# A change to a kernel

A Trainium2 kernel in raw Bass for eight cores. Each change is traced through the code before it is run; then its result is given, and at the end why.

## The inputs

From the reference program:

~~~python
D_MODEL = 1024
BATCH = 16
SEQ = 2048
DEPTH = 1
RET_HEADS = 4
RET_DK = 128
RET_DV = 256
RET_CHUNK = 128
NSA_HEADS = 8
NSA_KV_GROUPS = 2
NSA_GROUP_HEADS = NSA_HEADS // NSA_KV_GROUPS
NSA_DK = 64
CMP_BLOCK = 32
CMP_STRIDE = 16
CMP_HIDDEN = 256
SEL_BLOCK = 64
SEL_TOPK = 8
WINDOW = 512
D_FF = 2816
CONV_W = 3
EPS = 1e-6
NEG = -1e30
FORCE = 1e9
IN_SIZES = (RET_HEADS * RET_DK, RET_HEADS * RET_DK, RET_HEADS * RET_DV, RET_HEADS * RET_DV,
            NSA_HEADS * NSA_DK,
            NSA_KV_GROUPS * NSA_DK, NSA_KV_GROUPS * NSA_DK, NSA_KV_GROUPS * NSA_DK,
            NSA_KV_GROUPS * NSA_DK, NSA_KV_GROUPS * NSA_DK, NSA_KV_GROUPS * NSA_DK,
            3 * NSA_HEADS, D_MODEL, D_MODEL)
N_IN = sum(IN_SIZES)
def setup_inputs(seed: int = 0) -> dict:
    key = jax.random.key(seed)
    ks = jax.random.split(key, 24)
    f32 = jnp.float32
    def nrm(k, shape, fan_in):
        return jax.random.normal(k, shape, f32) * (fan_in ** -0.5)
    def gain(k, shape):
        return 1.0 + 0.01 * jax.random.normal(k, shape, f32)
    L = DEPTH
    return {
        "x": jax.random.normal(ks[0], (BATCH, SEQ, D_MODEL), f32),
        "norm_mix": gain(ks[1], (L, D_MODEL)),
        "w_in": nrm(ks[2], (L, D_MODEL, N_IN), D_MODEL),
        "ret_gn_g": gain(ks[3], (L, RET_HEADS * RET_DV)),
        "cmp_pos_k": 0.02 * jax.random.normal(ks[4], (L, CMP_BLOCK, NSA_DK), f32),
        "cmp_w1_k": nrm(ks[5], (L, CMP_BLOCK * NSA_DK, CMP_HIDDEN), CMP_BLOCK * NSA_DK),
        "cmp_b1_k": 0.01 * jax.random.normal(ks[6], (L, CMP_HIDDEN), f32),
        "cmp_w2_k": nrm(ks[7], (L, CMP_HIDDEN, NSA_DK), CMP_HIDDEN),
        "cmp_pos_v": 0.02 * jax.random.normal(ks[8], (L, CMP_BLOCK, NSA_DK), f32),
        "cmp_w1_v": nrm(ks[9], (L, CMP_BLOCK * NSA_DK, CMP_HIDDEN), CMP_BLOCK * NSA_DK),
        "cmp_b1_v": 0.01 * jax.random.normal(ks[10], (L, CMP_HIDDEN), f32),
        "cmp_w2_v": nrm(ks[11], (L, CMP_HIDDEN, NSA_DK), CMP_HIDDEN),
        "w_ret_o": nrm(ks[12], (L, RET_HEADS * RET_DV, D_MODEL), RET_HEADS * RET_DV),
        "w_nsa_o": nrm(ks[13], (L, NSA_HEADS * NSA_DK, D_MODEL), NSA_HEADS * NSA_DK),
        "w_out": nrm(ks[14], (L, D_MODEL, D_MODEL), D_MODEL),
        "norm_ffn": gain(ks[15], (L, D_MODEL)),
        "w_up": nrm(ks[16], (L, D_MODEL, 2 * D_FF), D_MODEL),
        "conv_w": nrm(ks[17], (L, CONV_W, D_FF), CONV_W),
        "conv_b": 0.01 * jax.random.normal(ks[18], (L, D_FF), f32),
        "w_down": nrm(ks[19], (L, D_FF, D_MODEL), D_FF),
        "norm_final": gain(ks[20], (D_MODEL,)),
    }
~~~

## The kernel

This version passes the check below. Parts that the changes do not touch are left out, as marked.

~~~python
import contextlib
import numpy as np
import ml_dtypes
import concourse.bass as bass
import concourse.mybir as mybir
from concourse.bass_utils import run_bass_kernel_spmd
F32 = mybir.dt.float32
BF16 = mybir.dt.bfloat16
ALU = mybir.AluOpType
AF = mybir.ActivationFunctionType
AXX = mybir.AxisListType.X
S_LEN = 2048
D = 1024
DFF = 2816
NFC = DFF // 128
# ... lines 16 to 19 left out
TT = 256
NSEQ = 2
NTOK = NSEQ * S_LEN
NTL = NTOK // TT
TPS = S_LEN // TT
class Lane:
    def __init__(self, eng, own=None):
# ... lines 27 to 30 left out
    def wait_ge(self, sem, value):
        if value > self.seen.get(sem.name, 0):
            self.seen[sem.name] = value
            self.e.wait_ge(sem, value)
    def settle(self, ins):
        self.n += 1
        ins.then_inc(self.own, 1)
        self.e.wait_ge(self.own, self.n)
def ordinals(order, *kinds):
    out = {}
    for lab in order:
        if lab[0] in kinds:
            out[lab] = len(out) + 1
    return out
def running(order, kinds, of):
    out = [0]
    for lab in order:
        if lab[0] in kinds:
# ... lines 49 to 66 left out
    qaug = np.zeros((2, 4, 4, S_LEN))
# ... lines 68 to 98 left out
class Prog:
# ... lines 100 to 103 left out
    def din(self, name, shape, dt=F32):
        self.in_names.append(name)
        return self.nc.dram_tensor(name, list(shape), dt, kind="ExternalInput").ap()
    def sb(self, name, shape, dt):
        self.uid += 1
        return self.st.enter_context(self.nc.sbuf_tensor(f"s{self.uid}_{name}", list(shape), dt))
    def sem(self, name):
        return self.sst.enter_context(self.nc.semaphore(name))
    def build(self):
# ... lines 113 to 127 left out
        self.w1 = [self.din("w1k", [2048, 256]), self.din("w1v", [2048, 256])]
        self.w2 = [self.din("w2k", [256, 64]), self.din("w2v", [256, 64])]
# ... lines 130 to 136 left out
        self.x1_scr = nc.dram_tensor("x1_scr", [NTOK, D], F32, kind="Internal").ap()
        self.ma_scr = nc.dram_tensor("ma_scr", [128, 8 * NTOK], BF16, kind="Internal").ap()
        self.mav = self.ma_scr.rearrange("p (c n) -> p c n", c=8)
        self.hT_scr = nc.dram_tensor("hT_scr", [128, 8, NTOK], BF16, kind="Internal").ap()
        self.wup_scr = nc.dram_tensor("wup_scr", [NFC, 128, 2048], BF16, kind="Internal").ap()
# ... lines 142 to 146 left out
        self.wgb_scr = nc.dram_tensor("wgb_scr", [128, 8192], BF16, kind="Internal").ap()
        self.wout_scr = nc.dram_tensor("wout_scr", [128, 8192], BF16, kind="Internal").ap()
        self.vs_scr = nc.dram_tensor("vs_scr", [128, NTOK // 128, 130], BF16, kind="Internal").ap()
        self.vw_scr = nc.dram_tensor("vw_scr", [128, NTOK // 128, 130], BF16, kind="Internal").ap()
        with contextlib.ExitStack() as st, contextlib.ExitStack() as sst:
            self.st, self.sst = st, sst
            self.banks = [st.enter_context(nc.psum_tensor(f"psf{i}", [128, 512], F32)) for i in range(7)]
# ... lines 154 to 156 left out
            self.SG = self.sb("SG", [128, NTOK // 128, 24], F32)
# ... lines 158 to 165 left out
            self.CR = [self.AR[:, 16384 + k * 4096:20480 + k * 4096].rearrange("p (g n) -> p g n", g=2) for k in range(2)]
            self.s_load = [self.sem(f"load{j}") for j in range(8)]
            self.s_wf = [self.sem(f"wf{j}") for j in range(22)]
            self.w_c, self.n_load = 36, 53
            self.s_cr, self.s_kc, self.s_w1, self.s_wn = self.sem("cr"), self.sem("kc"), self.sem("w1"), self.sem("wn")
            with contextlib.ExitStack() as st2, nc.psum_tensor("psbA", [128, 1024], BF16) as self.psb:
                self.st = st2
                self.alloc_x(2)
                self.pass_a()
# ... lines 175 to 190 left out
        self.xt = [self.sb(f"xt{i}", [128, D], F32) for i in range(4)]
# ... lines 192 to 197 left out
            lane.wait_ge(self.s_load[j], 16 * ((upto - j + 7) // 8))
    def load_cr(self, eng, s, k):
        for g in range(2):
            src = self.k_scr.rearrange("p k n -> k p n")[k, g * 64:(g + 1) * 64, :]
            src = src[:, s * S_LEN:(s + 1) * S_LEN]
            eng.dma_start(out=self.CR[k][0:64, g, :], in_=src).then_inc(self.s_cr, 16)
            eng.dma_start(out=self.CR[k][64:128, g, :].rearrange("p (t x) -> p t x", t=TPS)[:, :, 0:240],
                          in_=src.rearrange("p (t x) -> p t x", t=TPS)[:, :, 16:256]).then_inc(self.s_cr, 16)
    def hidden(self, eng, bank, k, nch, pairs):
        cr = self.CR[k].rearrange("p g (t q c) -> p g t q c", t=TPS, q=16)
        dst = bank[:, 0:256].rearrange("p (g t c) -> p g t c", g=2, t=TPS)
        for p in pairs:
            w = self.w1s[k][:, p, nch * 128:(nch + 1) * 128]
            q = 2 * (p % 8)
            if p < 8:
                ins = eng.matmul(dst, lhsT=w, rhs=cr[:, :, :, q, :], start=(p == 0), stop=False, skip_group_check=True)
            else:
                eng.matmul(dst[:, :, :, 0:15], lhsT=w, rhs=cr[:, :, :, q, 1:16], start=False, stop=(p == 15), skip_group_check=True)
                ins = eng.matmul(dst[:, :, 0:TPS - 1, 15], lhsT=w, rhs=cr[:, :, 1:TPS, q, 0], start=False, stop=(p == 15), skip_group_check=True)
        return ins
    def pass_a(self):
        nc = self.nc
        ident, psb, banks = self.ident, self.psb, self.banks
        xt, xn, ss, junk, mhalf = self.xt, self.xn, self.ss, self.junk, self.mhalf
        lg = np.log1p(-np.exp2(-5.0 - np.arange(4, dtype=np.float64)))
        decay = [float(np.exp(lg[h] * 128)) for h in range(4)]
        gen = banks[0:3]
# ... lines 225 to 234 left out
        hTs = [self.sb(f"hTA{b}", [128, 8, TT], BF16) for b in range(2)]
# ... lines 236 to 246 left out
        maT = self.sb("maT", [128, 8, TT], BF16)
# ... lines 248 to 250 left out
        on = self.sb("on4", [128, D], F32)
        stt = self.sb("stt", [128, 4, 6], F32)
        mv = self.sb("mv", [128, 4, 4], F32)
        SG = self.SG
        w2 = self.w2s
# ... lines 256 to 258 left out
        hidT = [self.sb(f"hidT{k}", [128, 2, 2, 127], BF16) for k in range(2)]
# ... lines 260 to 265 left out
        order = [("sq", k // 2, k % 2) for k in range(4)]
        halves = [project(t) for t in range(2)]
# ... lines 268 to 273 left out
        for t in range(NTL):
# ... lines 275 to 291 left out
            for i, lab in enumerate(core):
                order.append(lab)
                upto = ((i + 1) * len(fill) + len(core) - 1) // len(core)
                order += fill[n:upto]
# ... lines 296 to 303 stand in the diff
        gen_dve = running(order, GEN, {"q": 1, "g": 1, "ya": 1, "pos": 1})
        ti = ordinals(order, "tr", "rot", "zt")
# ... lines 306 to 310 left out
        s_x = [self.sem(f"r_x{i}") for i in range(4)]
        s_sq, s_rs, s_xn = self.sem("r_sq"), self.sem("r_rs"), self.sem("r_xn")
        s_tr, s_ta, s_td = self.sem("r_tr"), self.sem("r_ta"), self.sem("r_td")
        s_gen, s_ga, s_gd = self.sem("r_gen"), self.sem("r_ga"), self.sem("r_gd")
# ... lines 315 to 320 left out
        s_st, s_h, s_kv = self.sem("r_st"), [self.sem(f"r_h{i}") for i in range(2)], [self.sem(f"r_kv{i}") for i in range(2)]
        def pe_body(eng):
            pe = Lane(eng)
            def gen_bank(lab):
                i = gi[lab]
                if i > 3:
                    pe.wait_ge(s_ga, gen_act[i - 3])
                    pe.wait_ge(s_gd, gen_dve[i - 3])
                return gen[(i - 1) % 3]
# ... lines 330 to 335 left out
            for lab in order:
# ... lines 337 to 406 left out
                elif kind == "pos":
                    k, nch = lab[2], lab[3]
                    bank = gen_bank(lab)
                    pe.wait_ge(self.s_w1, 32)
                    pe.wait_ge(s_pb, 2)
                    for p in range(16):
# ... lines 413 to 427 stand in the diff
                                ins = eng.matmul(bank[g * 64:(g + 1) * 64, 0:127], lhsT=w2[0][:, nch, :], rhs=hidT[0][:, nch, g, :], start=(nch == 0), stop=(nch == 1), skip_group_check=True)
# ... lines 429 to 470 left out
        def act_body(eng):
            act = Lane(eng, s_act)
            for lab in order:
# ... lines 474 to 519 left out
                elif kind == "val":
                    sub = lab[2]
                    act.wait_ge(s_one, 1)
                    act.wait_ge(s_kv[b], 48 * (t // 2))
# ... lines 524 to 540 stand in the diff
                    act.wait_ge(s_R, ki[lab])
                    act.wait_ge(s_po, n + 1)
                    eng.copy(out=Rb[:].rearrange("p h e -> p (h e)"), in_=R[:].rearrange("p h e -> p (h e)")).then_inc(s_Rb, 1)
# ... lines 544 to 703 left out
        def sp_body(eng):
# ... lines 705 to 720 left out
            for lab in order:
# ... lines 722 to 724 left out
                if lab == ("inner", NTL - 1, 0):
                    sp.wait_ge(s_gen, gi[("g", NTL - 1, 1, 1)])
                    self.landed(sp, self.n_load)
                    for b2 in range(2):
                        sp.wait_ge(s_kv[b2], 48 * 4)
                    for k in range(2):
                        eng.dma_start(out=self.w1s[k].rearrange("p q n -> p (q n)"), in_=self.w1_scr[k]).then_inc(self.s_w1, 16)
# ... lines 732 to 737 stand in the diff
                    eng.dma_start(out=xt[k % 4][:], in_=self.x[k * 128:(k + 1) * 128, :]).then_inc(s_x[k % 4], 16)
                elif kind == "tr" and lab[2] == 1:
                    sp.wait_ge(s_ta, tr_act[ti[lab]])
# ... lines 741 to 753 left out
        with nc.Block() as block:
            block.tensor(pe_body)
            block.scalar(act_body)
# ... lines 757 to 764 stand in the diff
        LAT = 0.2
        order, fin, free = [], {}, {"SP": 0.0, "PE": 0.0, "ACT": 0.0, "DVE": 0.0, "POOL": 0.0}
        waiting = []
# ... lines 768 to 804 left out
        def run(main, begin, end):
# ... lines 806 to 808 left out
            while any(s for k in kinds for s in k):
# ... lines 810 to 828 left out
                w, s, _ = pick
                did[w] += s[0][1]
                take(s.pop(0))
        def pairs_of(n):
            pairs = self.pairs[n]
# ... lines 834 to 840 stand in the diff
                masked = j == i or (sel == 0 and i >= 4 and j == i - 4)
# ... lines 842 to 868 left out
        def group(name, pieces, us, follow, engine, ev, ev_us, more=()):
            out = []
            for i in range(pieces):
                lab = name + (i,)
                last = i == pieces - 1
                others = [(ev, engine, ev_us, [lab])] + list(more) if last else []
                out.append((lab, us, follow if i == 0 else [], (name, ev), others))
            return out
# ... lines 877 to 897 left out
        def epilogue(n):
# ... lines 899 to 905 left out
            for cc in range(0, 8, 2):
                e += group(("no", n, cc), 1, 0.87, [("otrev", n, 0), ("otrev", n, 1), ("gbev", n, cc)], "DVE", ("noev", n, cc), 0.69,
                           [(("merge", n, cc), "POOL", 1.17, [("noev", n, cc)])])
            for sub in range(2):
# ... lines 910 to 922 stand in the diff
        for n in range(NTL):
            waiting.append((("ldm", n), "SP", 0.0, [("wo", n - 1, 1, 1, 1)] if n >= 1 else []))
            for sub in range(2):
                waiting.append((("ldx", n, sub), "SP", 0.0, [("woev", n - 1, sub, 0), ("woev", n - 1, sub, 1)] if n >= 1 else []))
            if n >= 1 and n + 1 < NTL:
                waiting.append((("ldq", n + 1), "SP", 0.0, [("A",) + p for p in self.pairs[n - 1]]))
# ... lines 929 to 939 stand in the diff
        return order
    def pass_b(self):
        nc = self.nc
        ident, SG, KCM, VCO = self.ident, self.SG, self.KCM, self.VCO
        wnq, wno = self.wnq, self.wno
        scb, gen, acc = self.banks[0:3], self.banks[3:6], [self.banks[6], self.bank7]
# ... lines 946 to 948 left out
        AROW = (slice(96, 100), slice(32, 36))
        KST = [[self.KV0[:, g * S_LEN:(g + 1) * S_LEN] for g in range(2)], [self.sb(f"KST1{g}", [128, S_LEN], BF16) for g in range(2)]]
        KWT = [[self.KV0[:, (2 + g) * S_LEN:(3 + g) * S_LEN] for g in range(2)], [self.sb(f"KWT1{g}", [128, S_LEN], BF16) for g in range(2)]]
        VS1 = [self.sb(f"VS1{s}", [128, 16, 2, 65], BF16) for s in range(NSEQ)]
        VW1 = [self.sb(f"VW1{s}", [128, 16, 2, 65], BF16) for s in range(NSEQ)]
# ... lines 954 to 960 stand in the diff
        far = self.sb("far", [128, 128], BF16)
        impB = self.sb("impB", [128, 512], BF16)
        hTs = [self.sb(f"hTB_{b}", [128, 8, TT], BF16) for b in range(3)]
        QTs = [[self.sb(f"QT{b}{g}", [128, 4, TT], BF16) for g in range(2)] for b in range(2)]
        maT = self.sb("maTN", [128, 8, TT], BF16)
# ... lines 966 to 971 left out
        rdc = [self.sb(f"rdc{i}", [128, 16], F32) for i in range(2)]
# ... lines 973 to 978 left out
        qaug = self.cd["c_qaug"].rearrange("a (r t) -> a r t", r=4)
        self.pairs = []
# ... lines 981 to 987 stand in the diff
            self.pairs.append(out)
        order = self.b_order()
        pi = ordinals(order, "A")
        xi = ordinals(order, "X")
        vi = ordinals(order, "C")
# ... lines 993 to 999 stand in the diff
                if lab[-1] == 0:
                    gs[lab[:-1]] = len(gs) + 1
# ... lines 1002 to 1009 stand in the diff
        noi = ordinals(order, "noev")
# ... lines 1011 to 1014 left out
        last_pair = {n: max(pi[("A",) + p] for p in self.pairs[n]) for n in range(NTL)}
        s_act, s_dve = self.sem("a_act"), self.sem("a_dve")
        s_c, s_zero = self.sem("a_c"), self.sem("a_zero")
        s_h = [self.sem(f"a_h{i}") for i in range(3)]
        s_x = [self.sem(f"a_x{i}") for i in range(2)]
        s_m, s_wb = self.sem("a_m"), self.sem("a_wb")
        s_ks = [self.sem(f"a_ks{i}") for i in range(NSEQ)]
        s_qa = [self.sem(f"a_qa{i}") for i in range(2)]
        s_gen, s_ga, s_gd = self.sem("a_gen"), self.sem("a_ga"), self.sem("a_gd")
        s_cm, s_ct = self.sem("a_cm"), self.sem("a_ct")
        s_sc, s_exp, s_mask, s_pv = self.sem("a_sc"), self.sem("a_exp"), self.sem("a_mask"), self.sem("a_pv")
        s_fin, s_add, s_nso, s_mer = self.sem("a_fin"), self.sem("a_add"), self.sem("a_nso"), self.sem("a_mer")
        s_o = [self.sem(f"a_o{i}") for i in range(2)]
        def pe_body(eng):
            pe = Lane(eng)
            def gen_bank(g):
                i = gs[g]
                if i > 3:
                    was = g_list[i - 4]
                    ev = self.qev(*was[1:]) if was[0] == "q" else (reader[was[0]],) + was[1:]
                    if ev in ga:
                        pe.wait_ge(s_ga, ga[ev])
                    else:
# ... lines 1038 to 1044 stand in the diff
                        pe.wait_ge(s_ga, ga[ev])
                    else:
                        pe.wait_ge(s_gd, gd[ev])
            pe.wait_ge(s_zero, 1)
            for lab in order:
                kind, n = lab[0], lab[1]
                b = n % 2
                g_id = lab[:-1]
                if kind == "q":
# ... lines 1054 to 1060 stand in the diff
                    if dr == 1:
                        ins.then_inc(s_gen, 1)
                elif kind == "gb":
                    cc, dc = lab[2], lab[3]
                    bank = gen_bank(g_id)
                    pe.wait_ge(s_wb, 16)
                    for kc in range(8):
# ... lines 1068 to 1105 stand in the diff
                    pe.wait_ge(s_cm, cmi[("c_mask", n, sub)])
                    src = cpe[sub]
# ... lines 1108 to 1112 left out
                elif kind == "c_selT":
                    sub = lab[2]
                    bank = gen_bank(g_id)
                    pe.wait_ge(s_ct, cti[("c_top", n, sub)])
# ... lines 1117 to 1123 stand in the diff
                    pe.wait_ge(s_ks[s], 16 * 12)
                    pe.wait_ge(s_gd, gd[("c_sel", n, sub)])
                    pe.wait_ge(s_exp, p - 3)
                    eng.matmul(scb[(p - 1) % 3][:, :].rearrange("p (r t) -> p r t", r=4), lhsT=KT[0:KD[g], j * 128:(j + 1) * 128],
# ... lines 1128 to 1134 stand in the diff
                    V1 = (VS1 if sel else VW1)[s]
                    if j == j0:
# ... lines 1137 to 1169 left out
        def act_body(eng):
            act = Lane(eng, s_act)
            for lab in order:
# ... lines 1173 to 1179 stand in the diff
                        act.wait_ge(s_gen, ge[("c_pi", n - 1, sub)])
                        act.wait_ge(s_gen, ge[("c_po", n - 1, sub)])
                    eng.activation(out=cpe[sub][0:nb, g, :], in_=gen[(gs[src] - 1) % 3][0:nb, :], func=AF.Exp, scale=0.125).then_inc(s_ga, 1)
                elif kind == "qea":
                    rr = lab[2]
                    src = ("q", n, rr)
                    bank = gen[(gs[src] - 1) % 3]
                    act.wait_ge(s_gen, ge[src])
                    if n >= 2:
# ... lines 1189 to 1212 stand in the diff
                    act.wait_ge(s_gen, ge[src])
                    act.wait_ge(s_gd, gd[at_noi[m - 2]] if m > 2 else 0)
                    eng.activation(out=sgb[(m - 1) % 2][:], in_=gen[(gs[src] - 1) % 3][:, :], func=AF.Tanh, scale=0.5).then_inc(s_ga, 1)
# ... lines 1216 to 1220 left out
        def dve_body(eng):
# ... lines 1222 to 1232 left out
            for lab in order:
                kind, n = lab[0], lab[1]
                b = n % 2
                if kind == "qev":
# ... lines 1237 to 1240 left out
                    if n >= 2:
                        dve.wait_ge(s_sc, last_pair[n - 2])
                    for g in range(2):
                        ins = eng.tensor_copy(out=QTs[b][g][QROW[g], 2 * rr:2 * rr + 2, :], in_=bank[QROW[g], :].rearrange("p (a n) -> p a n", a=2))
# ... lines 1245 to 1251 stand in the diff
                    for g in range(2):
                        dve.wait_ge(s_ga, ga[("c_exp", n, sub, g)])
                    eng.tensor_tensor(out=pe3, in0=pe3, in1=cmask[0:nb, i * 128:(i + 1) * 128].unsqueeze(1).to_broadcast([nb, 8, 128]), op=ALU.mult).then_inc(s_cm, 1)
                elif kind == "c_imp":
# ... lines 1256 to 1264 left out
                    eng.tensor_tensor(out=it8[sub][:], in0=bank3[:, :, 1:33], in1=rdc[sub][:, 0:8].unsqueeze(2).to_broadcast([128, 8, 32]), op=ALU.mult).then_inc(s_gd, 1)
                elif kind == "c_o":
# ... lines 1267 to 1280 stand in the diff
                        dve.wait_ge(s_gen, ge[("c_selT", n - 1, sub)])
# ... lines 1282 to 1289 left out
                elif kind == "c_sel":
# ... lines 1291 to 1293 left out
                    for g in range(2):
                        ins = eng.tensor_copy(out=QTs[b][g][SROW[g], :, sub * 128:(sub + 1) * 128], in_=gen[(gs[src] - 1) % 3][SROW[g], 0:128].unsqueeze(1).to_broadcast([32, 4, 128]))
# ... lines 1296 to 1302 stand in the diff
                    pt3 = pt[:].rearrange("p (r t) -> p r t", r=4)
                    keep = caus if j == i else far
# ... lines 1305 to 1318 stand in the diff
                    sub = lab[2]
# ... lines 1320 to 1330 left out
                    eng.scalar_tensor_tensor(out=tmb[(m - 1) % 2][:], in0=sgb[(gbi[("gbev", n, cc)] - 1) % 2][:], scalar=1.0, in1=gen[(gs[src] - 1) % 3][:, :],
                                             op0=ALU.add, op1=ALU.mult).then_inc(s_gd, 1)
# ... lines 1333 to 1340 left out
        def pool_body(eng):
            pool = Lane(eng)
            for lab in order:
# ... lines 1344 to 1359 left out
                elif kind == "merge":
# ... lines 1361 to 1367 stand in the diff
            def load_keys(s, g, KT, d):
                src = self.k_scr.rearrange("p k n -> k p n")[d, g * 64:(g + 1) * 64, :]
                eng.dma_start(out=KT[s][g][QROW[g], :], in_=src[:, s * S_LEN:(s + 1) * S_LEN]).then_inc(s_ks[s], 16)
                eng.dma_start(out=KT[s][g][AROW[g], :], in_=self.cd["c_kaug"]).then_inc(s_ks[s], 16)
                if KT is KST:
# ... lines 1373 to 1437 stand in the diff
            block.tensor(pe_body)
# ... lines 1439 to 1442 left out
    def pass_f(self):
        nc = self.nc
        ident, psb, banks = self.ident, self.psb, self.banks
        xt, xn, ss, junk = self.xt, self.xn, self.ss, self.junk
        mhalf = self.mhalf
        wupB = self.sb("wupB", [128, 6, 2048], BF16)
        wups = self.wups + [wupB[:, i, :] for i in range(6)]
# ... lines 1450 to 1456 left out
        hTs = [self.sb(f"hTF{b}", [128, 8, TT], BF16) for b in range(2)]
# ... lines 1458 to 1462 left out
        order = [("sq", 0, 0), ("sq", 0, 1), ("xn", 0, 0), ("tr", 0, 0), ("xn", 0, 1), ("tr", 0, 1)]
# ... lines 1464 to 1489 left out
        for lab in order:
# ... lines 1491 to 1496 left out
        for lab in order:
# ... lines 1498 to 1510 left out
        s_x = [self.sem(f"f_x{i}") for i in range(4)]
# ... lines 1512 to 1514 left out
        s_o = [self.sem(f"f_o{i}") for i in range(2)]
# ... lines 1516 to 1639 left out
        def sp_body(eng):
            sp = Lane(eng)
            for k in range(2):
                eng.dma_start(out=xt[k][:], in_=self.x1_scr[k * 128:(k + 1) * 128, :]).then_inc(s_x[k], 16)
# ... lines 1644 to 1650 stand in the diff
                f1 = min(NFC, 4 * i + 4)
# ... lines 1652 to 1716 left out
~~~

## The check

Each version is built for the chip and then run in the instruction-level simulator with its race detector on. The run must end, and the outputs must be finite and agree with the reference within bounds. A version can fail by a data race, a semaphore race, a deadlock, NaN or inf, wrong values, a read of memory that it has not written, or a refusal by the build. The simulator fills memory that was never written with NaN and refuses most reads of bytes that still belong to an earlier tile.

## Change 1, to the kernel above

~~~diff
--- before.py
+++ after.py
@@ -296,8 +296,10 @@
                 n = max(n, upto)
         t = NTL - 1
         order += [("pos", t, k, nch) for k in range(2) for nch in range(2)]
-        order += [("rot", t, 1)] + [("ya", t, cc) for cc in range(4)]
-        order += [("hid", t, k, nch) for k in range(2) for nch in range(2)] + [("cmp", t, 0), ("cmp", t, 1)]
+        for s in range(NSEQ):
+            order += [("hid", t, s, k, nch) for k in range(2) for nch in range(2)] + [("cmp", t, s, k) for k in range(2)]
+            if s == 0:
+                order += [("rot", t, 1)] + [("ya", t, cc) for cc in range(4)]
         GEN = ("q", "k", "v", "g", "ga", "key", "val", "ya", "pos", "hid", "cmp")
         gi = ordinals(order, *GEN)
         gen_act = running(order, GEN, {"q": 1, "k": 1, "v": 1, "g": 1, "ga": 1, "key": 1, "val": 1, "hid": 1, "cmp": 1})
@@ -413,15 +415,15 @@
                         ins = eng.matmul(bank[:, 0:2], lhsT=self.w1s[k][:, p, nch * 128:(nch + 1) * 128], rhs=posb[k][:, 2 * p:2 * p + 2], start=(p == 0), stop=(p == 15))
                     ins.then_inc(s_gen, 1)
                 elif kind == "hid":
-                    k, nch = lab[2], lab[3]
+                    s, k, nch = lab[2:]
                     bank = gen_bank(lab)
-                    pe.wait_ge(self.s_cr, 128)
+                    pe.wait_ge(self.s_cr, 64 * (2 * s + k + 1))
                     self.hidden(eng, bank, k, nch, range(16)).then_inc(s_gen, 1)
                 elif kind == "cmp":
-                    k = lab[2]
+                    s, k = lab[2:]
                     bank = gen_bank(lab)
                     self.landed(pe, self.w_c + 4)
-                    pe.wait_ge(s_ga, gen_act[gi[("hid", t, k, 1)]])
+                    pe.wait_ge(s_ga, gen_act[gi[("hid", t, s, k, 1)]])
                     for g in range(2):
                         for nch in range(2):
                             if k == 0:
@@ -524,17 +526,19 @@
                     eng.copy(out=vst[b][:, :, sub, :, 0:64], in_=bank[:, 0:256].rearrange("p (w g d) -> p w g d", w=2, g=2))
                     eng.activation(out=SG[:, 2 * t + sub, :], in_=bank[:, 256:280], func=AF.Sigmoid).then_inc(s_ga, 1)
                 elif kind == "hid":
-                    k, nch = lab[2], lab[3]
+                    s, k, nch = lab[2:]
                     act.wait_ge(s_gd, gen_dve[gi[("pos", t, k, 1)]])
+                    if s == 1:
+                        act.wait_ge(s_gen, gi[("cmp", t, 0, k)])
                     eng.activation(out=hidT[k][:, nch, :, :], in_=bank[:, 0:256].rearrange("p (g c) -> p g c", g=2)[:, :, 0:127], func=AF.Gelu_apprx_tanh, bias=self.cb1[k][:, nch:nch + 1]).then_inc(s_ga, 1)
                 elif kind == "cmp":
-                    k = lab[2]
+                    s, k = lab[2:]
                     act.wait_ge(self.s_kc, 128)
                     for g in range(2):
                         if k == 0:
-                            ins = eng.copy(out=self.KCM[0][g][g * 64:(g + 1) * 64, 0:127], in_=bank[g * 64:(g + 1) * 64, 0:127])
+                            ins = eng.copy(out=self.KCM[s][g][g * 64:(g + 1) * 64, 0:127], in_=bank[g * 64:(g + 1) * 64, 0:127])
                         else:
-                            ins = eng.copy(out=self.VCO[0][g][0:127, 0:64], in_=bank[0:127, g * 64:(g + 1) * 64])
+                            ins = eng.copy(out=self.VCO[s][g][0:127, 0:64], in_=bank[0:127, g * 64:(g + 1) * 64])
                     ins.then_inc(s_ga, 1)
                 elif kind == "kv" and lab[3] == 1:
                     n = 2 * t + lab[2]
@@ -732,6 +736,12 @@
                         self.load_cr(eng, 0, k)
                     eng.dma_start(out=self.AR[:, 0:4096], in_=self.wnq_scr).then_inc(self.s_wn, 16)
                     eng.dma_start(out=self.AR[:, 4096:8192], in_=self.wno_scr).then_inc(self.s_wn, 16)
+                elif lab in (("hid", NTL - 1, 0, 1, 0), ("rot", NTL - 1, 1)):
+                    k = 0 if kind == "hid" else 1
+                    sp.wait_ge(s_gen, gi[("hid", NTL - 1, 0, k, 1)])
+                    for b2 in range(2):
+                        sp.wait_ge(s_kv[b2], 48 * (NTL // 2))
+                    self.load_cr(eng, 1, k)
                 if kind == "sq" and t >= 2:
                     k = 2 * t + lab[2]
                     sp.wait_ge(s_xn, k - 3)
@@ -757,8 +767,11 @@
             block.vector(dve_body)
             block.gpsimd(pool_body)
             block.sync(sp_body)
+    def at(self, n, sub):
+        s, i = ((1, 15 - n), (0, n))[sub]
+        return s, i, 16 * s + i
     def qev(self, n, rr):
-        return ("qea" if n == 0 or (n - 1) % TPS < 4 else "qev", n, rr)
+        return ("qea" if rr == 0 else "qev", n, rr)
     def b_order(self):
         LA = 3
         SLACK = 0.3
@@ -834,7 +847,7 @@
             a, c = [], []
             for p in pairs:
                 _, sub, g, sel, j = p
-                i = 2 * (n % TPS) + sub
+                i = self.at(n, sub)[1]
                 m = len(self.plist)
                 self.plist.append(p)
                 j0 = 0 if sel else max(0, i - 4)
@@ -910,13 +923,6 @@
                 for half in range(2):
                     e += group(("wo", n, sub, half), 2, 0.86, [("merge", n, 6)], "DVE", ("woev", n, sub, half), 0.69)
             return [gb, e]
-        def compress():
-            out = []
-            for k in range(2):
-                for nch in range(2):
-                    out += group(("hid", 1, k, nch), 2, 0.85, [], "ACT", ("hidev", 1, k, nch), 1.6)
-                out += group(("cmp", 1, k), 1, 0.5, [("hidev", 1, k, 0), ("hidev", 1, k, 1)], "ACT", ("cmpev", 1, k), 0.6)
-            return out
         self.plist, self.dlist = [], []
         order += [("ldh", 0), ("ldq", 0), ("ldh", 1), ("ldq", 1)]
         run([], prologue(0), [])
@@ -929,11 +935,8 @@
             if n + 2 < NTL:
                 waiting.append((("ldh", n + 2), "SP", 0.0, [("gb", n - 1, 6, 1), ("q", n - 1, 1, 1)] if n >= 1 else []))
             begin, end = prologue(n + 1) if n + 1 < NTL else [], epilogue(n - 1) if n else []
-            if n == 3:
-                end.append(compress())
-                waiting.append((("ldw", 8), "SP", 0.0, [("hid", 1, 1, 1, 1)]))
-            if n == TPS:
-                waiting.append((("ldw", 12), "SP", 0.0, [("A",) + p for p in self.pairs[TPS - 1]]))
+            if 4 <= n < 8:
+                waiting.append((("ldw", n), "SP", 0.0, []))
             run(pairs_of(n), begin, end)
         run([], [], epilogue(NTL - 1))
         settle_others(1e9)
@@ -954,7 +957,6 @@
         wgb = self.sb("wgb", [128, 8, D], BF16)
         wout = self.sb("wout", [128, 8, D], BF16)
         w2 = self.w2s
-        hidT = self.sb("hidT", [128, 2, 2, 127], BF16)
         xt = [self.sb(f"xt{i}", [128, D], F32) for i in range(2)]
         cmask = self.sb("cmask", [128, 2048], BF16)
         caus = self.sb("caus", [128, 128], BF16)
@@ -981,7 +983,7 @@
         for n in range(NTL):
             out = []
             for sub in range(2):
-                i = 2 * (n % TPS) + sub
+                i = self.at(n, sub)[1]
                 for g in range(2):
                     out += [(n, sub, g, 0, j) for j in range(max(0, i - 4), i + 1)]
                     out += [(n, sub, g, 1, j) for j in range(0, i + 1)]
@@ -993,7 +995,7 @@
         di = ordinals(order, "D")
         si = ordinals(order, "S")
         mi = ordinals(order, "B")
-        GEN = {"q": 2, "gb": 2, "wo": 2, "hid": 2, "cmp": 1, "no": 1, "otr": 1, "c_score": 1, "c_pi": 1, "c_po": 1, "c_selT": 1}
+        GEN = {"q": 2, "gb": 2, "wo": 2, "no": 1, "otr": 1, "c_score": 1, "c_pi": 1, "c_po": 1, "c_selT": 1}
         gs, ge = {}, {}
         for lab in order:
             if lab[0] in GEN:
@@ -1002,8 +1004,8 @@
                 if lab[-1] == GEN[lab[0]] - 1:
                     ge[lab[:-1]] = len(ge) + 1
         g_list = list(gs)
-        reader = {"c_score": "c_exp", "c_pi": "c_imp", "c_po": "c_o", "c_selT": "c_sel", "gb": "gbev", "no": "noev", "wo": "woev", "otr": "otrev", "hid": "hidev", "cmp": "cmpev"}
-        ga = ordinals(order, "c_exp", "qea", "gbev", "hidev", "cmpev")
+        reader = {"c_score": "c_exp", "c_pi": "c_imp", "c_po": "c_o", "c_selT": "c_sel", "gb": "gbev", "no": "noev", "wo": "woev", "otr": "otrev"}
+        ga = ordinals(order, "c_exp", "qea", "gbev")
         gd = ordinals(order, "qev", "c_imp", "c_o", "c_sel", "noev", "woev", "otrev")
         cmi = ordinals(order, "c_mask")
         cti = ordinals(order, "c_top")
@@ -1038,7 +1040,7 @@
                         pe.wait_ge(s_gd, gd[ev])
                 return gen[(i - 1) % 3]
             def q_ready(n):
-                pe.wait_ge(s_qa[n % 2], 32 * (n // 2 + 1))
+                pe.wait_ge(s_qa[n % 2], 64 * (n // 2 + 1))
                 for rr in range(2):
                     ev = self.qev(n, rr)
                     if ev in ga:
@@ -1054,7 +1056,7 @@
                     rr, dr = lab[2], lab[3]
                     bank = gen_bank(g_id)
                     pe.wait_ge(self.s_wn, 32)
-                    pe.wait_ge(s_h[n % 3], 16 * (n // 3 + 1))
+                    pe.wait_ge(s_h[n % 3], 32 * (n // 3 + 1))
                     for kc in range(8):
                         ins = eng.matmul(bank[:, dr * TT:(dr + 1) * TT], lhsT=wnq[:, kc, 2 * rr + dr, :, :].rearrange("p g d -> p (g d)"), rhs=hTs[n % 3][:, kc, :],
                                          start=(kc == 0), stop=(kc == 7))
@@ -1068,38 +1070,17 @@
                         ins = eng.matmul(bank[:, dc * TT:(dc + 1) * TT], lhsT=wgb[:, kc, (cc + dc) * 128:(cc + dc + 1) * 128], rhs=hTs[n % 3][:, kc, :], start=(kc == 0), stop=(kc == 7))
                     if dc == 1:
                         ins.then_inc(s_gen, 1)
-                elif kind == "hid":
-                    k, nch, piece = lab[2:]
-                    bank = gen_bank(g_id)
-                    pe.wait_ge(self.s_cr, 256)
-                    ins = self.hidden(eng, bank, k, nch, range(8 * piece, 8 * piece + 8))
-                    if piece == 1:
-                        ins.then_inc(s_gen, 1)
-                elif kind == "cmp":
-                    k = lab[2]
-                    bank = gen_bank(g_id)
-                    pe.wait_ge(s_ga, ga[("hidev", 1, k, 1)])
-                    for g in range(2):
-                        for nch in range(2):
-                            if k == 0:
-                                ins = eng.matmul(bank[g * 64:(g + 1) * 64, 0:127], lhsT=w2[0][:, nch, :], rhs=hidT[:, nch, g, :], start=(nch == 0), stop=(nch == 1), skip_group_check=True)
-                            else:
-                                ins = eng.matmul(bank[0:127, g * 64:(g + 1) * 64], lhsT=hidT[:, nch, g, :], rhs=w2[1][:, nch, :], start=(nch == 0), stop=(nch == 1), skip_group_check=True)
-                    ins.then_inc(s_gen, 1)
                 elif kind == "c_score":
                     sub, g = lab[2], lab[3]
-                    s, i = n // TPS, 2 * (n % TPS) + sub
+                    s, i, _ = self.at(n, sub)
                     nb = min(127, 8 * i + 8)
                     bank = gen_bank(g_id)
                     q_ready(n)
-                    if s == 1:
-                        pe.wait_ge(s_ga, ga[("cmpev", 1, 0)])
-                        pe.wait_ge(s_ga, ga[("cmpev", 1, 1)])
                     eng.matmul(bank[0:nb, :].rearrange("p (r t) -> p r t", r=4), lhsT=KCM[s][g][0:KD[g], 0:nb],
                                rhs=QTs[b][g][0:KD[g], :, sub * 128:(sub + 1) * 128], start=True, stop=True).then_inc(s_gen, 1)
                 elif kind in ("c_pi", "c_po"):
                     sub = lab[2]
-                    s, i = n // TPS, 2 * (n % TPS) + sub
+                    s, i, _ = self.at(n, sub)
                     nb = min(127, 8 * i + 8)
                     c0, c1 = (64, 97) if kind == "c_pi" else (0, 64)
                     bank = gen_bank(g_id)
@@ -1117,7 +1098,7 @@
                     eng.matmul(bank[0:96, 0:128], lhsT=SELB[sub][:, :], rhs=ident[:, :], start=True, stop=True).then_inc(s_gen, 1)
                 elif kind == "A":
                     _, _, sub, g, sel, j = lab
-                    s = n // TPS
+                    s = self.at(n, sub)[0]
                     p = pi[lab]
                     KT = (KST if sel else KWT)[s][g]
                     q_ready(n)
@@ -1128,7 +1109,7 @@
                                rhs=QTs[b][g][0:KD[g], :, sub * 128:(sub + 1) * 128], start=True, stop=True).then_inc(s_sc, 1)
                 elif kind == "C":
                     _, _, sub, g, sel, j = lab
-                    s, i = n // TPS, 2 * (n % TPS) + sub
+                    s, i, _ = self.at(n, sub)
                     j0 = 0 if sel else max(0, i - 4)
                     p = vi[lab]
                     d = di[("D",) + lab[1:5]]
@@ -1173,7 +1154,7 @@
                 kind, n = lab[0], lab[1]
                 if kind == "c_exp":
                     sub, g = lab[2], lab[3]
-                    nb = min(127, 8 * (2 * (n % TPS) + sub) + 8)
+                    nb = min(127, 8 * self.at(n, sub)[1] + 8)
                     src = ("c_score",) + lab[1:]
                     act.wait_ge(s_gen, ge[src])
                     if n >= 1:
@@ -1189,24 +1170,6 @@
                         act.wait_ge(s_sc, last_pair[n - 2])
                     for g in range(2):
                         ins = eng.copy(out=QTs[n % 2][g][QROW[g], 2 * rr:2 * rr + 2, :], in_=bank[QROW[g], :].rearrange("p (a n) -> p a n", a=2))
-                    ins.then_inc(s_ga, 1)
-                elif kind == "hidev":
-                    k, nch = lab[2], lab[3]
-                    src = ("hid",) + lab[1:]
-                    act.wait_ge(s_gen, ge[src])
-                    if k == 1:
-                        act.wait_ge(s_gen, ge[("cmp", 1, 0)])
-                    eng.activation(out=hidT[:, nch, :, :], in_=gen[(gs[src] - 1) % 3][:, 0:256].rearrange("p (g c) -> p g c", g=2)[:, :, 0:127], func=AF.Gelu_apprx_tanh, bias=self.cb1[k][:, nch:nch + 1]).then_inc(s_ga, 1)
-                elif kind == "cmpev":
-                    k = lab[2]
-                    src = ("cmp",) + lab[1:]
-                    bank = gen[(gs[src] - 1) % 3]
-                    act.wait_ge(s_gen, ge[src])
-                    for g in range(2):
-                        if k == 0:
-                            ins = eng.copy(out=KCM[1][g][g * 64:(g + 1) * 64, 0:127], in_=bank[g * 64:(g + 1) * 64, 0:127])
-                        else:
-                            ins = eng.copy(out=VCO[1][g][0:127, 0:64], in_=bank[0:127, g * 64:(g + 1) * 64])
                     ins.then_inc(s_ga, 1)
                 elif kind == "gbev":
                     src, m = ("gb",) + lab[1:], gbi[lab]
@@ -1245,7 +1208,7 @@
                     ins.then_inc(s_gd, 1)
                 elif kind == "c_mask":
                     sub = lab[2]
-                    i = 2 * (n % TPS) + sub
+                    i = self.at(n, sub)[1]
                     nb = min(127, 8 * i + 8)
                     pe3 = cpe[sub][0:nb, :, :].rearrange("p g (r t) -> p (g r) t", r=4)
                     dve.wait_ge(s_c, 64)
@@ -1267,14 +1230,14 @@
                     sub = lab[2]
                     src = ("c_po",) + lab[1:]
                     bank3 = gen[(gs[src] - 1) % 3][:, :].rearrange("p (h d) -> p h d", h=8)
-                    dve.settle(eng.tensor_tensor(out=rdc[sub][:, 8:16], in0=SG[:, 2 * n + sub, 0:8], in1=rdc[sub][:, 0:8], op=ALU.mult))
+                    dve.settle(eng.tensor_tensor(out=rdc[sub][:, 8:16], in0=SG[:, self.at(n, sub)[2], 0:8], in1=rdc[sub][:, 0:8], op=ALU.mult))
                     dve.wait_ge(s_gen, ge[src])
                     if n >= 2:
                         dve.wait_ge(s_nso, nsi[("nso", n - 2, sub)])
                     eng.tensor_tensor(out=ONSs[b][sub][:], in0=bank3, in1=rdc[sub][:, 8:16].unsqueeze(2).to_broadcast([128, 8, 64]), op=ALU.mult).then_inc(s_gd, 1)
                 elif kind == "c_top":
                     sub = lab[2]
-                    i = 2 * (n % TPS) + sub
+                    i = self.at(n, sub)[1]
                     im, sb_ = imps[sub], SELB[sub]
                     dve.wait_ge(s_gd, gd[("c_imp", n, sub)])
                     if n >= 1:
@@ -1296,7 +1259,7 @@
                     ins.then_inc(s_gd, 1)
                 elif kind == "B":
                     _, _, sub, g, sel, j = lab
-                    i = 2 * (n % TPS) + sub
+                    i = self.at(n, sub)[1]
                     p = xi[("X",) + lab[1:]]
                     pt = pe_[(p - 1) % 6]
                     dve.wait_ge(s_exp, p)
@@ -1305,14 +1268,14 @@
                     eng.tensor_tensor(out=pt3, in0=pt3, in1=keep[:].unsqueeze(1).to_broadcast([128, 4, 128]), op=ALU.mult).then_inc(s_mask, 1)
                 elif kind == "D":
                     _, _, sub, g, sel = lab
-                    i = 2 * (n % TPS) + sub
+                    i = self.at(n, sub)[1]
                     d = di[lab]
                     goff = (8 if sel else 16) + g * 4
                     rd = rdd[(d - 1) % 4]
                     psv3 = acc[(d - 1) % 2][:, 0:260].rearrange("p (r c) -> p r c", r=4)
                     dve.wait_ge(s_pv, vi[("C", n, sub, g, sel, i)])
                     dve.settle(eng.reciprocal(out=rd[:], in_=psv3[:, :, 64]))
-                    dve.settle(eng.tensor_tensor(out=rd[:], in0=rd[:], in1=SG[:, 2 * n + sub, goff:goff + 4], op=ALU.mult))
+                    dve.settle(eng.tensor_tensor(out=rd[:], in0=rd[:], in1=SG[:, self.at(n, sub)[2], goff:goff + 4], op=ALU.mult))
                     dve.wait_ge(s_add, d - 2)
                     eng.tensor_tensor(out=ft[(d - 1) % 2][:], in0=psv3[:, :, 0:64], in1=rd[:].unsqueeze(2).to_broadcast([128, 4, 64]), op=ALU.mult).then_inc(s_fin, 1)
                 elif kind == "otrev":
@@ -1361,7 +1324,7 @@
                     cc = lab[2]
                     m = noi[("noev", n, cc)]
                     pool.wait_ge(s_gd, gd[("noev", n, cc)])
-                    pool.wait_ge(s_m, 16 * (n + 1))
+                    pool.wait_ge(s_m, 32 * (n + 1))
                     eng.tensor_tensor(out=maT[:, cc:cc + 2, :], in0=tmb[(m - 1) % 2][:].rearrange("p (a n) -> p a n", a=2), in1=maT[:, cc:cc + 2, :], op=ALU.add).then_inc(s_mer, 1)
         def sp_body(eng):
             sp = Lane(eng)
@@ -1373,65 +1336,59 @@
                     eng.dma_start(out=KT[s][g][SROW[g], :], in_=self.cd["c_ehot"]).then_inc(s_ks[s], 16)
             def load_values(s, V, scr):
                 eng.dma_start(out=V[s][:].rearrange("p k g d -> p k (g d)"), in_=scr[:, s * 16:(s + 1) * 16, :]).then_inc(s_ks[s], 16)
-            eng.dma_start(out=hTs[0][:], in_=self.hT_scr[:, :, 0:TT]).then_inc(s_h[0], 16)
+            def halves(dst, scr, n, sem):
+                for sub in range(2):
+                    c0 = self.at(n, sub)[2] * 128
+                    eng.dma_start(out=dst[:, :, sub * 128:(sub + 1) * 128], in_=scr[:, :, c0:c0 + 128]).then_inc(sem, 16)
+            def positions(n):
+                for sub in range(2):
+                    c0 = self.at(n, sub)[1] * 128
+                    for g in range(2):
+                        eng.dma_start(out=QTs[n % 2][g][AROW[g], :, sub * 128:(sub + 1) * 128], in_=qaug[g * 4:(g + 1) * 4, :, c0:c0 + 128]).then_inc(s_qa[n % 2], 16)
+            halves(hTs[0], self.hT_scr, 0, s_h[0])
             sp.wait_ge(s_zero, 1)
-            for g in range(2):
-                eng.dma_start(out=QTs[0][g][AROW[g], :, :], in_=qaug[g * 4:(g + 1) * 4, :, 0:TT]).then_inc(s_qa[0], 16)
+            positions(0)
             eng.dma_start(out=cmask[0:127, :], in_=self.cd["c_cmask"]).then_inc(s_c, 16)
             for dst, src in ((caus, "c_caus"), (far, "c_far"), (impB, "c_impB")):
                 eng.dma_start(out=dst[:], in_=self.cd[src]).then_inc(s_c, 16)
-            for g in range(2):
-                load_keys(0, g, KWT, 3)
-                load_keys(0, g, KST, 2)
-            load_values(0, VW1, self.vw_scr)
-            load_values(0, VS1, self.vs_scr)
-            eng.dma_start(out=hTs[1][:], in_=self.hT_scr[:, :, TT:2 * TT]).then_inc(s_h[1], 16)
+            for s in (1, 0):
+                for g in range(2):
+                    load_keys(s, g, KWT, 3)
+                    load_keys(s, g, KST, 2)
+                load_values(s, VW1, self.vw_scr)
+                load_values(s, VS1, self.vs_scr)
+            halves(hTs[1], self.hT_scr, 1, s_h[1])
+            eng.dma_start(out=wgb[:].rearrange("p k n -> p (k n)"), in_=self.wgb_scr).then_inc(s_wb, 16)
+            eng.dma_start(out=wout[:].rearrange("p k n -> p (k n)"), in_=self.wout_scr).then_inc(s_wb, 16)
             for lab in order:
                 kind, n = lab[0], lab[1]
-                b = n % 2
-                if lab == ("ldx", 0, 0):
-                    eng.dma_start(out=wgb[:].rearrange("p k n -> p (k n)"), in_=self.wgb_scr).then_inc(s_wb, 16)
-                    eng.dma_start(out=wout[:].rearrange("p k n -> p (k n)"), in_=self.wout_scr).then_inc(s_wb, 16)
-                elif lab in (("ldx", 1, 0), ("ldx", 1, 1)):
-                    self.load_cr(eng, 1, lab[2])
-                elif kind == "ldx" and n in (3, 4):
-                    load_keys(1, lab[2], (KWT, KST)[n - 3], 6 - n)
-                elif lab == ("ldx", 5, 0):
-                    load_values(1, VW1, self.vw_scr)
-                elif lab == ("ldx", 5, 1):
-                    load_values(1, VS1, self.vs_scr)
                 if kind == "ldw":
-                    if n == 8:
-                        sp.wait_ge(s_gen, ge[("hid", 1, 1, 1)])
-                    else:
-                        sp.wait_ge(s_sc, last_pair[TPS - 1])
-                    for fc in range(n - (8 if n == 8 else 4), n, 2):
-                        for f in (fc, fc + 1):
-                            eng.dma_start(out=self.wups[f], in_=self.wup_scr[f]).then_inc(self.s_wf[f], 16)
-                if kind == "ldx":
-                    k = 2 * n + lab[2]
-                    sp.wait_ge(s_o[k % 2], 16 * (k // 2))
-                    eng.dma_start(out=xt[k % 2][:], in_=self.x[k * 128:(k + 1) * 128, :]).then_inc(s_x[k % 2], 16)
+                    for f in (2 * n - 8, 2 * n - 7):
+                        eng.dma_start(out=self.wups[f], in_=self.wup_scr[f]).then_inc(self.s_wf[f], 16)
+                elif kind == "ldx":
+                    sub = lab[2]
+                    r0 = self.at(n, sub)[2] * 128
+                    sp.wait_ge(s_o[sub], 16 * n)
+                    eng.dma_start(out=xt[sub][:], in_=self.x[r0:r0 + 128, :]).then_inc(s_x[sub], 16)
                 elif kind == "ldm":
                     if n >= 1:
                         sp.wait_ge(s_gen, ge[("wo", n - 1, 1, 1)])
-                    eng.dma_start(out=maT[:], in_=self.mav[:, :, n * TT:(n + 1) * TT]).then_inc(s_m, 16)
+                    halves(maT, self.mav, n, s_m)
                 elif kind == "ldh" and n >= 2:
                     if n >= 3:
                         sp.wait_ge(s_gen, ge[("gb", n - 3, 6)])
                         sp.wait_ge(s_gen, ge[("q", n - 3, 1)])
-                    eng.dma_start(out=hTs[n % 3][:], in_=self.hT_scr[:, :, n * TT:(n + 1) * TT]).then_inc(s_h[n % 3], 16)
+                    halves(hTs[n % 3], self.hT_scr, n, s_h[n % 3])
                 elif kind == "ldq" and n >= 1:
-                    pos0 = (n % TPS) * TT
                     if n >= 2:
                         sp.wait_ge(s_sc, last_pair[n - 2])
-                    for g in range(2):
-                        eng.dma_start(out=QTs[b][g][AROW[g], :, :], in_=qaug[g * 4:(g + 1) * 4, :, pos0:pos0 + TT]).then_inc(s_qa[b], 16)
+                    positions(n)
                 elif kind == "woev":
-                    k = 2 * n + lab[2]
-                    if gd[lab] == max(gd[("woev", n, lab[2], h)] for h in range(2)):
+                    sub = lab[2]
+                    r0 = self.at(n, sub)[2] * 128
+                    if gd[lab] == max(gd[("woev", n, sub, h)] for h in range(2)):
                         sp.wait_ge(s_gd, gd[lab])
-                        eng.dma_start(out=self.x1_scr[k * 128:(k + 1) * 128, :], in_=xt[k % 2][:]).then_inc(s_o[k % 2], 16)
+                        eng.dma_start(out=self.x1_scr[r0:r0 + 128, :], in_=xt[sub][:]).then_inc(s_o[sub], 16)
             for k in range(2):
                 sp.wait_ge(s_o[k], 16 * NTL)
         with nc.Block() as block:
@@ -1644,7 +1601,7 @@
             eng.dma_start(out=gff[:], in_=self.g_ffn_row).then_inc(s_g, 16)
             for dst, src in ((cw, self.convw), (cb, self.convb), (gfin, self.g_fin)):
                 eng.dma_start(out=dst[:], in_=src).then_inc(s_c, 16)
-            for fc in range(12, NFC):
+            for fc in range(8, NFC):
                 eng.dma_start(out=wups[fc], in_=self.wup_scr[fc]).then_inc(self.s_wf[fc], 16)
             wd = self.wdn_scr.rearrange("(f p) n -> p f n", p=128)
             for i in range(6):
~~~

### Trace

1. Hunks in order.
   - Pass A order: `hid` and `cmp` labels gain `s`. Sequence 1's compression joins the tail, and `rot`/`ya` move after sequence 0's.
   - PE `hid`/`cmp`: new `s_cr` thresholds.
   - ACT `hid`/`cmp`: a `hidT` reuse wait; targets become `KCM[s]`, `VCO[s]`.
   - SP pass A: two new `load_cr(eng, 1, k)`.
   - `at(n, sub)`: sub 0 is sequence 1, block 15-n; sub 1 is sequence 0, block n. `qev` now splits by `rr`.
   - `b_order`: `compress` goes; `ldw` labels come at n=4..7.
   - Pass B: `hidT`, `hid`, `cmp` and their evictions go. Indices go through `at`. `s_qa`, `s_h`, `s_m` thresholds double.
   - Pass B SP: loads split into halves; all keys and values load up front.
   - Pass F: loads start at `wups[8]`.

2. Label shapes. `s, k, nch = lab[2:]` fits `("hid", t, s, k, nch)`, and `s, k = lab[2:]` fits `("cmp", t, s, k)`. `gi`, `gen_act` and `gen_dve` are rebuilt from the new order. The bank rotation `gen[(i - 1) % 3]` waits on counts from that same order, so the move of `rot` and `ya` shifts both sides together.

3. Can `CR[k]` be overwritten while read? SP runs `sp.wait_ge(s_gen, gi[("hid", NTL - 1, 0, k, 1)])` first. That increment sits on the last matmul of the last read of `CR[k]` for sequence 0, and matmuls complete in program order. The wait for the source data covers all sixteen tiles: 48 × 8 = 384 on each `s_kv`, eight tiles per parity with three DMAs each. The issuing lines of the last kv stores are left out.

4. Deadlock at the tail? At label `("hid",15,0,1,0)` SP waits for `hid(0,0,1)`, which needs only `s_cr` 64, already issued at `inner`. At `rot` it waits for `hid(0,1,1)`, needing 128, also issued. PE's `hid(1,0,·)` wants 192 and `hid(1,1,·)` wants 256, and both loads precede any later SP work. No printed wait points backward.

5. `s_cr` arithmetic. One `load_cr` is 2 groups × 2 DMAs × 16 = 64, so thresholds are 64, 128, 192, 256. Can different increments meet 64? Loads k=0 and k=1 are issued in one loop (`w1s[0]`, `CR[0]`, `w1s[1]`, `CR[1]`) on one semaphore. The Trainium skill's DMA page says two DMAs in flight on one semaphore can fill each other's count, and that completion is not FIFO per issuing engine. On the chip this is a real hazard unless something else orders the loads. The old wait of 128 covered everything.

6. How exposed is it in the simulator? PE first passes `pe.wait_ge(self.s_w1, 32)`, whose second DMA is issued after load k=0, then runs four `pos` groups of 16 matmuls. The loads start back at `inner`, so roughly 1 MB per k has time to land. For 192, load (1,0) is issued after `hid(0,0,1)`, and load (1,1) only after the whole k=1 hidden computation, 48 matmuls of up to 256 columns. Before the wait come `cmp`, `rot` and four `ya`. So k=0 is ahead by several microseconds.
   The same structure occurs at `pe.wait_ge(s_wb, 16)` with `wgb` and `wout` issued back to back on `s_wb`, and that version passes the detector. This is evidence about the detector, not an ordering. The doubt stays open.

7. `hidT[k]` reuse: ACT for s=1 waits on `gi[("cmp", t, 0, k)]`, so PE has finished reading. PE's `cmp` then waits on `gen_act[gi[("hid", t, s, k, 1)]]`. `KCM[1]`/`VCO[1]` writes sit behind `s_kc` 128. What those eight loads cover is left out. Pass B's removed `cmpev` waits are replaced by pass A finishing first.

8. `at` by hand: n=0 gives (1,15,31) and (0,0,0); n=7 gives (1,8,24) and (0,7,7); n=15 gives (1,0,16) and (0,15,15). Every block 0..31 occurs once, so `x1_scr` rows are written once. `SG[:, at[2], ...]` matches the 32 blocks pass A fills as `2 * t + sub`.
   `nb` is 127 for i=15 and 8 for i=0, and `c_exp`, `c_mask`, `c_score`, `c_pi` and `c_po` agree on it.

9. Counts in pass B. `positions` issues 2 subs × 2 groups × 16 = 64, matching `64 * (n // 2 + 1)`. `halves` gives 32 per tile, matching `s_h` and `s_m`. Are successive uses separated? `ldh` waits for `gb` and `q` of n-3, `ldm` for `wo` of n-1, and `ldq` for `last_pair[n - 2]`; each of those follows consumption of the previous load. `xt[sub]` with `s_o[sub]` at 16n equals the old `k % 2`, `k // 2` form.

10. Keys: each s gets two groups × (KWT 2 + KST 3) plus two values = 12 DMAs, matching `s_ks[s]` 192. All follow `s_zero`. Where `KST1`/`KWT1` gap rows are zeroed is left out, but the old sequence 1 loads had no other zeroing wait in SP either.

11. `qev`: `qea` for rr=0 and `qev` for rr=1. `q_ready` and `gen_bank` look the name up in `ga` or `gd`. ACT and DVE write different `2 * rr` head slices, and both wait on `last_pair[n - 2]` for n ≥ 2. No new sharing.

12. `ldw` at n=4..7 loads f = 0..7 with no wait. The old load of 0..7 waited only for the last `hid`, so it overlays `CR`/`w1s`, whose readers are now all in pass A. f = 8..11 waited for the end of sequence 0's keys; that sequence now runs to the last tile, and pass F loads them from 8. Each `s_wf[f]` still receives 16 once.

13. Ranking. No count mismatch, stale read or cycle emerges. The riskiest new access is the PE read of `CR[k]` after `s_cr` 64 or 192. Issue gaps and the intervening PE work separate the loads in time, but no line strictly closes it. The forecast is a pass, with a semaphore race as the chief alternative.

Verdict before the run: it passes the check (chance of passing: 62 in 100).

### Result

The version failed with a semaphore race.

~~~text
SemaphoreRace: PE (I-7308) waits for semaphore $130 cr >= 192, which can be met by SP (I-10726) (incremented it to 144), SP (I-10727) (incremented it to 160), SP (I-10728) (incremented it to 176), SP (I-10729) (incremented it to 192) and also by SP (I-10731) (incremented it to 208), SP (I-10732) (incremented it to 224), SP (I-10733) (incremented it to 240), SP (I-10734) (incremented it to 256): on hardware the wait may pass after either.
~~~

## Trying a fix

Steps 5 and 6 found this fault. PE's `cr >= 192` counts load (1,0), which SP raised from 144 to 192; load (1,1), 208 to 256, follows without a wait for that load. SP must wait before it. The 64 wait and `s_wb` 16 are partial counts too; 128 and 32 cover both pairs.

~~~diff
--- before.py
+++ after.py
@@ -418,5 +418,5 @@
                     s, k, nch = lab[2:]
                     bank = gen_bank(lab)
-                    pe.wait_ge(self.s_cr, 64 * (2 * s + k + 1))
+                    pe.wait_ge(self.s_cr, max(128, 64 * (2 * s + k + 1)))
                     self.hidden(eng, bank, k, nch, range(16)).then_inc(s_gen, 1)
                 elif kind == "cmp":
@@ -740,4 +740,5 @@
                     k = 0 if kind == "hid" else 1
                     sp.wait_ge(s_gen, gi[("hid", NTL - 1, 0, k, 1)])
+                    sp.wait_ge(self.s_cr, 128 + 64 * k)
                     for b2 in range(2):
                         sp.wait_ge(s_kv[b2], 48 * (NTL // 2))
@@ -1066,5 +1067,5 @@
                     cc, dc = lab[2], lab[3]
                     bank = gen_bank(g_id)
-                    pe.wait_ge(s_wb, 16)
+                    pe.wait_ge(s_wb, 32)
                     for kc in range(8):
                         ins = eng.matmul(bank[:, dc * TT:(dc + 1) * TT], lhsT=wgb[:, kc, (cc + dc) * 128:(cc + dc + 1) * 128], rhs=hTs[n % 3][:, kc, :], start=(kc == 0), stop=(kc == 7))
~~~

Load (1,1) is now issued only after `s_cr` has reached 192, so its increments follow every one that PE's wait counts. Sequence 0 waits for both of its loads at 128, and sequence 1's loads come after those reads. All awaited DMAs are issued earlier, so no cycle arises, and no semaphore is added. The remaining risk is a second fault elsewhere in the large change, in lines left out, that this race hid. Chance of passing: 80 in 100.

The patched version passed the check.

The run confirms the patch as a whole, not on a chip, and no hunk alone. It cures the fault. `hid` (0, 0, 0) now also waits for load (0, 1), the first `gb` for `wout`, and SP for load (1, 0) before load (1, 1), so those overlaps are given up. The forecast's "sequence 1's loads come after those reads" is too wide: load (1, 0) follows `hid` (0, 0, 1) and may precede the reads of `CR[1]`.

## Why change 1 failed

A count on a shared semaphore does not say which load supplied it. An increment that a wait does not count is safe when it is ordered after the wait or after the increments that the wait counted. The rest comes from the Trainium skill's DMA page: the engines of a DMA finish independently.

On a chip the result could be wrong: PE could read `CR[0]` with some of sequence 0's keys still in it (not run). On `s_cr` the original kernel waited for the full total of the loads issued so far, so no later increment could stand in.

The trace in hindsight. Step 6 went wrong, carried into step 13. It reached the right place, then judged "k=0 is ahead by several microseconds" as if a time gap were an order. The 48 matmuls counted there are right, but they order nothing about DMA landing.

Step 6 also took `pe.wait_ge(s_wb, 16)` passing as evidence about the detector. That carried too far: the 192 wait was reported. Why neither `s_wb` nor the 64 or 128 wait was reported first is not settled by the message.

In the patched version `hid` (0, 0, 0) already waits for 128, and load (1, 0) comes after it. SP's own wait for 128 before load (1, 0) adds no order beyond that; its wait for 192 is the one that load (1, 1) needs. The counts in steps 5 and 9 hold.

To carry over. When a wait for the total of several DMA loads is split into partial thresholds on one semaphore, check that each later load is issued only after the earlier count was waited for, or give each load its own semaphore; a time gap between issues is no order.
